# A change to a kernel

A Trainium2 kernel in Tile. Each change is traced through the code before it is run; then its result is given, and at the end why.

## The inputs

From the reference program:

~~~python
D_MODEL = 1024
BATCH = 1
SEQ = 256
DEPTH = 2
D_MIX = D_MODEL
RET_HEADS = 4
RET_HEAD_DIM = 128
RET_WIDTH = RET_HEADS * RET_HEAD_DIM
RET_CHUNK = 128
GDN_HEADS = 4
GDN_HEAD_DIM = 128
GDN_WIDTH = GDN_HEADS * GDN_HEAD_DIM
GDN_CHUNK = 64
CONV_K = 5
D_FF = 2816
MEM_LEN = 256
XATTN_HEADS = 4
XATTN_HEAD_DIM = D_MODEL // XATTN_HEADS
ROPE_BASE = 10000.0
NORM_EPS = 1e-6
N_SUBLAYERS = 4
IN_COLS = 4 * RET_WIDTH + 4 * GDN_WIDTH + 4 * GDN_HEADS
IN_SPLITS = (RET_WIDTH, 2 * RET_WIDTH, 3 * RET_WIDTH, 4 * RET_WIDTH,
             4 * RET_WIDTH + 3 * GDN_WIDTH, 4 * RET_WIDTH + 4 * GDN_WIDTH,
             4 * RET_WIDTH + 4 * GDN_WIDTH + 2 * GDN_HEADS)
DEPTH_2 = 1
SSM_EXPAND = 2
SSM_D_INNER = SSM_EXPAND * D_MODEL
SSM_HEAD_DIM = 64
SSM_N_HEADS = SSM_D_INNER // SSM_HEAD_DIM
SSM_N_GROUPS = 4
SSM_D_STATE = 128
SSM_CONV = 4
SSM_CHUNK = 128
SSM_CONV_DIM = SSM_D_INNER + 2 * SSM_N_GROUPS * SSM_D_STATE
ATT_HEAD_DIM = 128
ATT_HEADS_PER_GROUP = 4
def setup_inputs(seed=0):
    out = dict(first_inputs(seed))
    for name, value in second_inputs(seed + 1).items():
        if name != "x":
            out[name + "_2"] = value
    return out
def setup_inputs(seed=0):
    import zlib
    import numpy as np
    out = dict(_drawn_inputs(seed))
    spreads = {}
    factors = {'gdn_norm': 3.676,
     'norm_mix_2': 3.123,
     'b_gate_2': 22.393,
     'conv_b_2': 8.0,
     'd_skip_2': 30.528,
     'ssm_norm_2': 5.119,
     'norm_ffn_2': 3.335}
    for name, (base, spread) in spreads.items():
        noise = np.random.default_rng([zlib.crc32(name.encode()), seed]).standard_normal(out[name].shape)
        drawn = base * np.exp(spread * noise) if base else spread * noise
        out[name] = __import__('jax').numpy.asarray(drawn.astype(out[name].dtype))
    for name, factor in factors.items():
        out[name] = (out[name] * factor).astype(out[name].dtype)
    return out
~~~

## The kernel

This version passes the check below. Parts that the changes do not touch are left out, as marked.

~~~python
import math
from contextlib import ExitStack
import numpy as np
import concourse.bass as bass
import concourse.tile as tile
from concourse import mybir
from concourse._compat import with_exitstack
F32 = mybir.dt.float32
F32R = mybir.dt.float32r
I32 = mybir.dt.int32
AF = mybir.ActivationFunctionType
ALU = mybir.AluOpType
AX = mybir.AxisListType
P = 128
# ... lines 15 to 53 left out
class Net:
    def __init__(self, ctx, tc, a):
# ... lines 56 to 65 left out
        self.ps = ctx.enter_context(tc.tile_pool(name="ps", bufs=8, space=bass.MemoryType.PSUM))
# ... lines 67 to 79 left out
        self.w2 = None
# ... lines 81 to 93 left out
    def pool(self, ctx, name, bufs):
        return ctx.enter_context(self.tc.tile_pool(name=name, bufs=bufs, reuse_waits="tile"))
    def more_weights(self):
        if self.w2 is None:
            self.w2_stack = ExitStack()
            self.w2 = self.w2_stack.enter_context(self.tc.tile_pool(name="w2", bufs=8, side="right", reuse_waits="tile"))
# ... lines 100 to 104 left out
    def bank(self):
        return self.ps.tile([P, 512], F32, tag="bank", name="bank")
# ... lines 107 to 110 left out
        raw = self.rawp.tile([P, 1024], F32, tag="raw", name="raw")
        pool = pool or self.wp
        hi, lo = into or [pool.tile([P, 1024], F32R, tag=x, name=x) for x in ("hi", "lo")]
# ... lines 114 to 127 left out
        hi, lo = self.rows_unit(w, k0, nk, c0, nc_, pool)
# ... lines 129 to 138 left out
    def split(self, hi, lo, src, scale=1.0):
# ... lines 140 to 183 left out
    def normed(self, src, g, r):
        xg = self.nrm.tile([P, D], F32, tag="xg", name="xg", bufs=2)
        for o, s, gg in zip(self.halves(xg), self.halves(src), self.halves(g)):
            if r is None:
                self.nc.vector.tensor_tensor(o, s, gg, ALU.mult)
            else:
                self.nc.vector.scalar_tensor_tensor(o, s, r, gg, ALU.mult, ALU.mult)
        return xg
    def new_xT(self):
        return (self.xp.tile([P, 8, 256], F32R, tag="xh", name="xh"),
                self.xp.tile([P, 8, 256], F32R, tag="xl", name="xl"))
    def to_xT(self, src, xT, t, k0=0, nk=8, scale=1.0):
        for q in range(0, nk, 4):
            m = min(4, nk - q)
            b = self.bank()
            for i in range(m):
                self.nc.tensor.transpose(b[:, i * P:(i + 1) * P], src[:, (q + i) * P:(q + i + 1) * P], self.ident)
            ix = (slice(None), slice(k0 + q, k0 + q + m), slice(t * P, (t + 1) * P))
            self.split(xT[0][ix], xT[1][ix], b[:, :m * P].rearrange("p (k c) -> p k c", k=m), scale)
    def set_pre(self, t, g, defer):
        pool = self.nc.gpsimd
        r = None if defer else self.rstd(self.halves(self.x[t]), D, pool)
        xg = self.normed(self.x[t], g, r)
        if defer:
            r = self.rstd(self.halves(self.x[t]), D, pool)
            rh, r2 = self.small(1, "rh"), self.small(1, "r2")
            pool.tensor_scalar(rh, r, 0.5, None, ALU.mult)
            self.mark = pool.tensor_scalar(r2, rh, r, None, ALU.mult)
            self.factor[t] = rh, r2
        if t == 0:
            self.xT = None
        def go():
            if self.xT is None:
                self.xT = self.new_xT()
            self.to_xT(xg, self.xT, t)
        self.pre[t] = go
    def take_pre(self, t):
        if self.pre[t]:
            self.pre[t]()
            self.pre[t] = None
    def run_late(self):
        if self.late:
            late, self.late = self.late, None
            late()
    def residual(self, t, acc, gpost, post, gpre, defer):
        V = self.nc.vector
        if gpost is None:
            for xh, s in zip(self.halves(self.x[t]), acc):
                V.tensor_tensor(xh, s, xh, ALU.add)
        else:
            r = self.rstd(acc, D, self.nc.gpsimd)
            hg = self.nrm.tile([P, D], F32, tag="xg", name="hg", bufs=2)
            for o, s, g in zip(self.halves(hg), acc, self.halves(gpost)):
                if post == 1.0:
                    V.tensor_tensor(o, s, g, ALU.mult)
                else:
                    V.scalar_tensor_tensor(o, s, post, g, ALU.mult, ALU.mult)
            for xh, s in zip(self.halves(self.x[t]), self.halves(hg)):
                V.scalar_tensor_tensor(xh, s, r, xh, ALU.mult, ALU.add)
        if gpre is not None:
            self.set_pre(t, gpre, defer)
    def gate_up(self, wg, wu, j, q, pool=None):
        loads = []
        for i, w in enumerate((wg, wu)):
            src = w[q * 256:(q + 1) * 256, j * 256:(j + 1) * 256].rearrange("(k p) f -> p k f", p=P)
            loads.append((lambda r, i=i: r.rearrange("p (k a f) -> p k a f", k=2, a=2)[:, :, i, :], src))
        return self.unit(loads, pool=pool)
    def ffn(self, wg, wu, wd, gpost_src, post, gpre_src, defer, hook=None, final=None):
        nc = self.nc
        with ExitStack() as es:
            early = self.w2 is not None
            w2 = self.more_weights()
            hp = self.pool(es, "hT", 4)
            wk = self.pool(es, "ffw", 2)
            gpost = gpre = None
            gu, dn = {}, {}
            hT = {}
            acc = {}
            pend = []
            cnt = [0]
            last = {}
            factor = self.factor
            rows = []
            def wpool(kind, j):
                cnt[0] += 1
                if kind == "dn" and j > 6 or j == 1:
                    return w2
                return self.wp if j == 10 or cnt[0] % 3 == 0 else w2
            def load_gu(j):
                return [[u.rearrange("p (k a f) -> p k a f", k=2, a=2) for u in self.gate_up(wg, wu, j, q, wpool("gu", j))] for q in range(4)]
            def new_h(j):
                if j not in hT:
                    hT[j] = [hp.tile([P, 2, 256], F32R, tag=n, name=n) for n in ("hh", "hl")]
                return hT[j]
# ... lines 278 to 284 stand in the diff
                bb = b.rearrange("p (a f) -> p a f", a=2)
                ix = slice(t * P, (t + 1) * P)
# ... lines 287 to 294 stand in the diff
                rh, r2 = factor[t]
                last["A"] = nc.scalar.activation(th, b[:, 0:256], AF.Tanh, scale=rh)
                nc.vector.scalar_tensor_tensor(th, th, 1.0, b[:, 0:256], ALU.add, ALU.mult)
                last["V"] = nc.vector.scalar_tensor_tensor(h, th, r2, b[:, 256:512], ALU.mult, ALU.mult)
                def tail():
                    tb = self.bank()
                    for i in range(2):
                        nc.tensor.transpose(tb[:, i * P:(i + 1) * P], h[:, i * P:(i + 1) * P], self.ident)
                    hh, hl = new_h(j)
                    self.split(hh[:, :, ix], hl[:, :, ix], tb[:, :256].rearrange("p (k c) -> p k c", k=2))
                pend.append(tail)
            def factor_rows():
                b = self.bank()
                for t in range(2):
                    nc.tensor.matmul(b[:, t * P:(t + 1) * P], lhsT=self.ones.to_broadcast([P, P]), rhs=diag[t], start=True, stop=True)
                r = wk.tile([P, 256], F32, tag="rows", name="rows", bufs=1)
                nc.scalar.copy(r, b[:, :256])
                return r.unsqueeze(1).to_broadcast([P, 2, 256])
            def by_channels(i, j):
                if j not in gu:
                    gu[j] = load_gu(j)
                b = self.bank()
                bb = b.rearrange("p (a c) -> p a c", a=2)
                xh, xl = xT
                c = slice(i * P, (i + 1) * P)
                for k in range(8):
                    wh, wl = gu[j][k // 2]
                    for a in range(2):
                        self.mm3(bb[:, a], wh[:, k % 2, a, c], wl[:, k % 2, a, c], xh[:, k], xl[:, k], k == 0 and a == 0, k == 7 and a == 1)
                s = wk.tile([P, 2, 256], F32, tag="gu", name="s")
                th = wk.tile([P, 256], F32, tag="th", name="th")
                if not rows:
                    rows.append(factor_rows())
                nc.vector.tensor_tensor(s, bb, rows[0], ALU.mult)
                last["A"] = nc.scalar.activation(th, s[:, 0], AF.Tanh)
                nc.vector.scalar_tensor_tensor(th, th, 1.0, s[:, 0], ALU.add, ALU.mult)
                last["V"] = nc.vector.scalar_tensor_tensor(th, th, 2.0, s[:, 1], ALU.mult, ALU.mult)
                hh, hl = new_h(j)
                self.split(hh[:, i], hl[:, i], th)
            def DN(t, j, qs=(0, 1)):
                if j not in dn:
                    dn[j] = [self.unit_rows(wd, 2 * j + q, 1, 0, D, wpool("dn", j)) for q in range(2)]
                if t not in acc:
                    acc[t] = [self.bank() for _ in range(2)]
                hh, hl = hT[j]
                ix = slice(t * P, (t + 1) * P)
                order = [(q, n) for q in qs for n in range(2)]
                if j == 10:
                    order.sort(key=lambda o: o[1])
                for q, n in order:
                    wh, wl = dn[j][q]
                    c = slice(n * 512, (n + 1) * 512)
                    self.mm3(acc[t][n], hh[:, q, ix], hl[:, q, ix], wh[:, 0, c], wl[:, 0, c],
                             j == 0 and q == 0, j == 10 and q == 1)
            def fin(t):
                self.residual(t, acc[t], gpost, post, gpre, defer)
                if final:
                    final(t)
            gu[0] = load_gu(0)
            if early:
                gu[1] = load_gu(1)
            self.take_pre(0)
            self.fence = self.last
            xT = self.xT
# ... lines 359 to 370 stand in the diff
            for t in range(2):
                diag.append(wk.tile([P, P], F32, tag="dg", name="dg"))
                with self.tc.issue_after(last["V"].ins):
                    nc.vector.tensor_scalar(diag[t], self.ident, factor[t][0], None, ALU.mult)
            DN(0, 1)
            self.fence = []
            for j in range(2, 11):
                by_channels(0, j)
                flush()
                if j == 2:
                    DN(1, 0)
                elif j < 9:
                    DN(0, j - 1)
                by_channels(1, j)
                if j < 8:
                    DN(1, j - 1)
                if hook:
                    with self.tc.issue_after(last["A"].ins), self.tc.issue_after(last["V"].ins):
                        next(hook, None)
                if j == 8:
                    with self.tc.issue_after(last["A"].ins):
                        gpost = None if gpost_src is None else self.gain(gpost_src, nc.scalar)
                        gpre = None if gpre_src is None else self.gain(gpre_src, nc.scalar)
            DN(0, 8)
            DN(0, 9)
            DN(0, 10)
            fin(0)
            DN(1, 7)
            DN(1, 8)
            self.prime()
            DN(1, 9)
            if defer:
                self.take_pre(0)
            DN(1, 10)
            self.late = lambda: fin(1)
    def proj_tokens(self, xT, w, c0, use, n=512, pool=None, between=None):
        u = self.unit_rows(w, 0, 2, c0, n, pool)
        yield
        banks = [self.bank() for _ in range(2)]
        for q in range(4):
            wh, wl = u
            if q < 3:
                u = self.unit_rows(w, 2 * q + 2, 2, c0, n, pool)
            for t in range(2):
                if between and (q, t) == (3, 1):
                    between()
                ix = slice(t * P, (t + 1) * P)
                for k in range(2):
                    kk = 2 * q + k
                    self.mm3(banks[t][:, :n], xT[0][:, kk, ix], xT[1][:, kk, ix], wh[:, k], wl[:, k], kk == 0, kk == 7)
            if q == 3:
                use(banks)
            yield
    def proj_channels(self, xT, w, c0, use, pool=None):
        u = self.unit_rows(w, 0, 4, c0, 256, pool)
        yield
        b = self.bank()
        for q in range(2):
            wh, wl = u
            if q < 1:
                u = self.unit_rows(w, 4, 4, c0, 256, pool)
            for i in range(2):
                c = slice(i * P, (i + 1) * P)
                o = b[:, i * 256:(i + 1) * 256]
                for k in range(4):
                    kk = 4 * q + k
                    self.mm3(o, wh[:, k, c], wl[:, k, c], xT[0][:, kk], xT[1][:, kk], kk == 0 and i == 0, kk == 7 and i == 1)
            if q == 1:
                use(b)
            yield
    def stream(self, items):
        items = [(it + ({},))[:3] for it in items]
        next(items[0][0])
        for i, (gen, n, hooks) in enumerate(items):
            for q in range(n):
                if q == n - 1 and i + 1 < len(items):
                    next(items[i + 1][0])
                next(gen, None)
                if q in hooks:
                    hooks[q]()
                yield
    def run(self, *items):
        for _ in self.stream(items):
# ... lines 454 to 537 left out
    def rotary_tables(self):
        nc, V = self.nc, self.nc.vector
        nc.scalar.dma_start(self.cst1, self.a["consts"][:, C_ONE:C_END])
        once = self.nrm.tile([P, C_ALL - C_END], F32, tag="xg", name="once", bufs=2)
# ... lines 542 to 569 left out
    def mem_xT(self, l):
# ... lines 571 to 573 left out
        for t in range(2):
            m = self.nrm.tile([P, D], F32, tag="xg", name="m", bufs=2)
# ... lines 576 to 592 left out
        raw = cp.tile([P, 8, 16], F32, tag="abr", name="abr")
# ... lines 594 to 609 left out
    def mixer(self, l, mT, vmem, gpre_src):
# ... lines 611 to 613 left out
        with ExitStack() as es:
            bp = self.pool(es, "mix", 1)
            wk = self.pool(es, "mixw", 6)
            ch4 = lambda: bp.tile([P, 1024], F32, tag="ch4", name="ch4", bufs=8)
            xg4 = lambda: self.nrm.tile([P, D], F32, tag="xg", name="xg4", bufs=2)
# ... lines 619 to 665 left out
            def values(n, hooks={}, between=None):
                return (self.proj_tokens(mT, a["xattn_v"][l], n * 512, put_v(n), between=between), 4, hooks)
# ... lines 668 to 717 left out
            def retention():
                qT, kTr, v = ret["rq"], ret["rk"], ret["rv"]
                o = tm(ch4())
                pt = [ch4().rearrange("p (h m c) -> p h m c", h=2, m=2) for _ in range(2)]
# ... lines 722 to 800 left out
            def out_k(t, k, u):
                if t not in acc:
                    acc[t] = [self.bank() for _ in range(2)]
# ... lines 804 to 809 left out
            fill = self.stream([
                values(0, between=lambda: self.take_pre(1)), *qkv(1, {0: s}), *qkv(2, {0: s, 1: s, 3: s}),
# ... lines 812 to 819 left out
            more = lambda n=1: [next(fill, None) for _ in range(n)]
            more(1)
            self.run_late()
            self.take_pre(0)
# ... lines 824 to 867 left out
            def inverse(d):
                near = 0 if d == 0 else P
                first, second = (self.half[0], self.half[1]) if d == 0 else (self.half[1], self.half[0])
                md = bp.tile([P, 16, 4, 2, 2], F32, tag="md", name="md", bufs=2)
# ... lines 872 to 883 left out
                m16 = bp.tile([P, 16, 16], F32, tag="m16", name="m16", bufs=2)
# ... lines 885 to 899 left out
                zd = bp.tile([P, 8, 32], F32, tag="m16", name="zd", bufs=2)
# ... lines 901 to 909 left out
                f = bp.tile([P, 8, 32], F32, tag="md", name="f", bufs=2)
# ... lines 911 to 935 left out
                f = bp.tile([P, 8, 32], F32, tag="md", name="f2", bufs=2)
# ... lines 937 to 957 left out
            Y = [tm(ch4()) for _ in range(2)]
            def solve():
# ... lines 960 to 963 left out
                for n in range(2):
# ... lines 965 to 976 left out
                    for m in range(2):
                        r = [order[d][m] for d in range(2)]
                        if m:
                            bs = [self.bank() for _ in range(2)]
# ... lines 981 to 988 left out
                        bs = [self.bank() for _ in range(2)]
# ... lines 990 to 995 left out
            for _ in solve():
# ... lines 997 to 1017 left out
            for _ in fill:
# ... lines 1019 to 1030 left out
    def cross(self, l, mT, vmem, gpre_src):
        nc, V, A, T = self.nc, self.nc.vector, self.nc.scalar, self.nc.tensor
        a = self.a
        with ExitStack() as es:
# ... lines 1035 to 1045 left out
            for i in range(4):
# ... lines 1047 to 1049 left out
                if i == 1:
                    self.take_pre(0)
                if i == 2:
                    self.take_pre(1)
# ... lines 1054 to 1074 left out
            def trans(h):
# ... lines 1076 to 1080 left out
                pT[h] = wk.tile([P, 2, 256], F32, tag="pT", name="pT", bufs=1)
# ... lines 1082 to 1089 left out
            def out_k(t, k, u):
                if t not in acc:
                    acc[t] = [self.bank() for _ in range(2)]
# ... lines 1093 to 1125 left out
            for k in range(2, 8):
                if k == 7:
                    self.take_pre(0)
# ... lines 1129 to 1137 left out
    def second(self, out):
# ... lines 1139 to 1142 left out
        with ExitStack() as es:
            bp = self.pool(es, "blk", 1)
            wk = self.pool(es, "blkw", 12)
            dp = es.enter_context(self.tc.tile_pool(name="rows", bufs=1, space=bass.MemoryType.DRAM))
# ... lines 1147 to 1165 left out
            def three(which, s):
                us = [self.qkv_unit(which, s, 0)]
                yield
                banks = [self.bank() for _ in range(2)]
# ... lines 1170 to 1177 left out
            def use_three(which, s, banks):
                if which == 2:
                    v = wk.tile([P, 2, 384], F32, tag="v3", name="v3", bufs=1)
# ... lines 1181 to 1188 left out
            def turn(which):
                d = wk.tile([P, 3, 256], F32, tag=f"qk{which}", name="qk", bufs=1)
# ... lines 1191 to 1202 left out
            def bcs(g):
                u = bc_unit(g, 0)
                yield
                bc = wk.tile([P, 2, 256], F32, tag="bc", name="bc", bufs=2)
# ... lines 1207 to 1220 left out
            def xsn(g, i):
                def use(b):
                    if i == 0:
                        res["xsc"] = wk.tile([P, 4, 256], F32, tag="xsc", name="xsc", bufs=1)
                    put_conv(res["xsc"][:, 2 * i:2 * i + 2].rearrange("p a c -> p (a c)"), lambda m: 4 * g + 2 * i + m)(b)
                return self.proj_channels(xT, w, X0 + g * 512 + i * 256, use)
            def turn_xs(g):
                xs = wk.tile([P, 2, 512], F32, tag="xs", name="xs", bufs=1)
# ... lines 1229 to 1234 left out
            def use_z(g):
                def use(banks):
                    sz = two(self.nrm.tile([P, D], F32, tag="xg", name="sz", bufs=2))
# ... lines 1238 to 1357 left out
            def attend(s):
                qT, kT, v = res["q"], res["k"], res["v"]
                sc = 128.0 ** -0.5
                for t in range(2):
                    m = P * (t + 1)
                    sm = wk.tile([P, 768], F32, tag="sm", name="sm", bufs=1)
# ... lines 1364 to 1376 left out
                    pT = wk.tile([P, 768], F32, tag="pT", name="pT", bufs=1)
# ... lines 1378 to 1388 left out
                    o = wk.tile([P, P], F32, tag="oa", name="oa", bufs=2)
# ... lines 1390 to 1395 left out
            def use_gate(n):
                def use(banks):
                    if n == 2:
                        x = wk.tile([P, 4, 256], F32, tag="xsc", name="gx", bufs=1).rearrange("p a c -> p (a c)")
# ... lines 1400 to 1410 left out
            bq, bz = ([self.bank() for _ in range(2)] for _ in range(2))
# ... lines 1412 to 1423 left out
            self.take_pre(0)
# ... lines 1425 to 1434 left out
            self.take_pre(1)
# ... lines 1436 to 1452 left out
            for _ in range(14):
                next(fill)
            for r in range(4):
# ... lines 1456 to 1464 left out
                for c in chains:
                    for _ in c:
                        pass
            for _ in fill:
                pass
            new_acc = lambda: {t: [self.bank() for _ in range(2)] for t in range(2)}
            def gemm(acc, t, lT, us, first, last, by_half=False, between=None, at=0):
# ... lines 1472 to 1475 left out
                for i, (k, n) in enumerate(order):
                    if between and i == len(us) + at:
                        between()
                    hi, lo, kk = lT(k)
                    c = slice(n * 512, (n + 1) * 512)
                    self.mm3(acc[t][n], hi[:, kk, ix], lo[:, kk, ix], us[k][0][:, c], us[k][1][:, c], k == first, k == last)
            load = lambda name, k, into=None: self.rows_unit(a[name][0], k, 1, 0, D, into=into)
            def units(name, ks):
                return {k: load(name, k) for k in ks}
            att = lambda k: (aT[0], aT[1], k)
            us, acc = units("w_att_out_2", range(4)), new_acc()
            for t in range(2):
                gemm(acc, t, att, us, 0, 3)
                for n in range(2):
                    V.scalar_tensor_tensor(gt[2 + n, t], gt[2 + n, t], 1.0, acc[t][n], ALU.add, ALU.mult)
            ssm_ = lambda k: (yT[k // 8][0], yT[k // 8][1], k % 8)
            acc = new_acc()
            flat = lambda pair: [x.rearrange("p a c -> p (a c)") for x in pair]
            two_units = lambda pair: [[x[:, n * D:(n + 1) * D] for x in flat(pair)] for n in range(2)]
            ua = {}
            for k in range(12):
                us = units("w_ssm_out_2", (k,))
                for t in range(2):
                    gemm(acc, t, ssm_, us, 0, 15)
                if k == 6:
                    room = [flat(new_aT()),
                            (wk.tile([P, D], F32R, tag="xs", name="wh", bufs=1), self.gp.tile([P, D], F32R, tag="gain", name="wl")),
                            (bp.tile([P, D], F32R, tag="am", name="wh"), self.nrm.tile([P, D], F32R, tag="xg", name="wl", bufs=2))]
                    ua = {n: load("w_mix_out_2", n, r) for n, r in enumerate(room)}
            us = units("w_ssm_out_2", range(12, 16))
            last_units, xm = self.new_xT(), self.new_xT()
            def take_gt(t):
                for n in range(2):
                    self.to_xT(gt[n, t], xm, t, 4 * n, 4, 0.5)
            for t in range(2):
                gemm(acc, t, ssm_, us, 0, 15, True, (lambda: take_gt(0)) if t else None)
                for n in range(2):
                    V.scalar_tensor_tensor(gt[n, t], gt[n, t], 1.0, acc[t][n], ALU.add, ALU.mult)
                    V.tensor_tensor(gt[n, t], gt[n, t], gt[2 + n, t], ALU.add)
            gpre = self.gain(a["norm_ffn_2"][0:1])
            acc = new_acc()
            mix = lambda k: (xm[0], xm[1], k)
            ua[3] = load("w_mix_out_2", 3)
            for t in range(2):
                if t == 0:
                    self.fence = self.last
                gemm(acc, t, mix, ua, 0, 7, True, None if t else lambda: take_gt(1))
                if t == 0:
                    room = two_units(last_units) + two_units(lay_y())
                    ub = {4 + n: load("w_mix_out_2", 4 + n, r) for n, r in enumerate(room)}
            self.prime()
            gemm(acc, 0, mix, ub, 0, 7, True)
            self.residual(0, acc[0], None, 1.0, gpre, True)
            gemm(acc, 1, mix, ub, 0, 7, True, lambda: self.take_pre(0), 2)
            self.late = lambda: self.residual(1, acc[1], None, 1.0, gpre, True)
STAGES = [f"{n}_{l}" for l in range(2) for n in ("ffn1", "mix", "xat", "ffn2")] + ["blk2_0"]
def build(ctx, tc, a, out, stages=STAGES):
    net = Net(ctx, tc, a)
    nc = tc.nc
    first = ExitStack()
    if not stages[0].startswith("blk2"):
        net.first_block(first)
    idx = {"ffn1": 0, "mix": 1, "xat": 2, "ffn2": 3}
    def deferred(st):
        return st.startswith("ffn")
    def pre_of(st):
        n, l = st.rsplit("_", 1)
        return a["norm_mix_2"][0:1] if n == "blk2" else a["norm_pre"][int(l), idx[n]:idx[n] + 1]
    def setup(l):
        if l == 0:
            net.rotary_tables()
        yield from net.mixer_params(l)
        yield
        yield from net.mem_xT(l)
    if stages[0].startswith("mix"):
        for _ in setup(0):
            pass
    def units_of(st):
        n, l = st.rsplit("_", 1)
        l = int(l)
        if n.startswith("ffn"):
            return [lambda q=q: net.gate_up(a[n + "_gate"][l], a[n + "_up"][l], 0, q) for q in range(4)]
        if n == "mix":
            return [lambda: net.rows_unit(a["xattn_v"][l], 0, 2, 0, 512)]
# ... lines 1560 to 1565 stand in the diff
    g0 = net.bcast(net.gp, pre_of(stages[0]), D, "gain", nc.sync)
    net.stash = [u() for u in units[:2]]
    load_x(1)
    net.stash += [u() for u in units[2:]]
    for t in range(2):
        net.set_pre(t, g0, deferred(stages[0]))
    def final(t):
        r = net.rstd(net.halves(net.x[t]), D)
        o = net.halves(net.normed(net.x[t], net.gfin, None))
        nc.vector.tensor_scalar(o[0], o[0], r, None, ALU.mult)
        nc.scalar.activation(o[1], o[1], AF.Copy, scale=r)
        for n in range(2):
            nc.sync.dma_start(out[0, t * P:(t + 1) * P, n * 512:(n + 1) * 512], o[n])
    lay = None
    for i, st in enumerate(stages):
        n, l = st.rsplit("_", 1)
        l = int(l)
        nxt = pre_of(stages[i + 1]) if i + 1 < len(stages) else None
        net.first_units = units_of(stages[i + 1]) if i + 1 < len(stages) else None
        df = nxt is not None and deferred(stages[i + 1])
        if n in ("mix", "blk2"):
            net.no_more_weights()
        if n == "ffn1":
            net.ffn(a["ffn1_gate"][l], a["ffn1_up"][l], a["ffn1_down"][l], a["norm_post"][l, 0:1], 0.5, nxt, df, setup(l))
        if n == "ffn2":
            net.ffn(a["ffn2_gate"][l], a["ffn2_up"][l], a["ffn2_down"][l], a["norm_post"][l, 3:4], 0.5, nxt, df)
        if n == "mix":
            lay = ExitStack()
            vmem = net.pool(lay, "layer", 1).tile([P, 2, D], F32, tag="vmem", name="vmem")
            net.mixer(l, net.mT, vmem, nxt)
        if n == "xat":
            net.cross(l, net.mT, vmem, nxt)
            lay.close()
            lay = None
    if lay:
        lay.close()
    if not stages[-1].startswith("blk2"):
        net.run_late()
    net.no_more_weights()
    first.close()
    if stages[-1].startswith("blk2"):
        net.first_units = [lambda q=q: net.gate_up(a["w_ffn_gate_2"][0], a["w_ffn_up_2"][0], 0, q) for q in range(4)]
        net.second(out)
        net.gfin = net.gain(a["norm_final_2"].rearrange("(o d) -> o d", o=1))
        net.ffn(a["w_ffn_gate_2"][0], a["w_ffn_up_2"][0], a["w_ffn_down_2"][0], None, 1.0, None, False, None, final)
        net.no_more_weights()
        net.run_late()
        return
    net.no_more_weights()
    for t in range(2):
        nc.sync.dma_start(out[0, t * P:(t + 1) * P, :], net.x[t])
_INS = ["x", "mem", "positions", "norm_pre", "norm_post", "mem_norm", "ffn1_gate", "ffn1_up", "ffn1_down", "w_in",
        "gdn_conv", "ret_log_gamma", "gdn_a_log", "gdn_dt_bias", "gdn_norm", "w_out", "xattn_q", "xattn_k", "xattn_v",
        "xattn_o", "ffn2_gate", "ffn2_up", "ffn2_down", "norm_mix_2", "w_in_2", "b_gate_2", "conv_w_2", "conv_b_2",
        "dt_bias_2", "a_log_2", "d_skip_2", "ssm_norm_2", "w_ssm_out_2", "w_att_out_2", "w_mix_out_2", "norm_ffn_2",
        "w_ffn_gate_2", "w_ffn_up_2", "w_ffn_down_2", "norm_final_2"]
def kernel(**inputs):
    import concourse.bacc as _bacc
    from concourse.bass_utils import run_bass_kernel_spmd as _run
    nc = _bacc.Bacc("TRN2", target_bir_lowering=False, num_devices=1)
    arrays = {n: np.ascontiguousarray(inputs[n]) for n in _INS}
    arrays.update(consts=shape_constants(), rope=rope_tables(), amask=attention_masks())
    arrays = {f"in_{n}_dram": v for n, v in arrays.items()}
    aps = {n[3:-5]: nc.dram_tensor(n, v.shape, mybir.dt.from_np(v.dtype), kind="ExternalInput").ap() for n, v in arrays.items()}
    out = nc.dram_tensor("out_0_dram", (1, 256, D), F32, kind="ExternalOutput").ap()
    with tile.TileContext(nc) as tc:
        with ExitStack() as ctx:
            build(ctx, tc, aps, out)
    r = _run(nc, [arrays], core_ids=[0])
    return r.results[0]["out_0_dram"]
~~~

## The check

Each version is built for the chip and then run in the instruction-level simulator with its race detector on. The run must end, and the outputs must be finite and agree with the reference within bounds. A version can fail by a data race, a semaphore race, a deadlock, NaN or inf, wrong values, a read of memory that it has not written, or a refusal by the build. The simulator fills memory that was never written with NaN and refuses most reads of bytes that still belong to an earlier tile. Tile gives a tile its slot at its first write; tiles of one tag take their slots in the order in which the code first writes them, while other ready work may be reordered; a deadlock over slots is found when the kernel is built. The race detector takes semaphore waits and drains, with what follows from them, as order. Queue order serves between TensorE's matmuls and transposes, except in the row-tile case below; on another engine it does not order a compute instruction's write after an earlier compute instruction's read, whatever the distance. It also counts as data races, when nothing orders them, two engines on one PSUM bank and 32-partition quadrant, reads included; two matmuls from different row tiles of one tiling mode into one bank and quadrant; and two Pool instructions in which different Q7 cores both read or both write the same 16 partitions, the cores being counted from each operand's start partition. A wait on an engine's compute instruction covers its earlier compute instructions. Most reads of SBUF or PSUM bytes last written under another tensor's name are refused, padding included.

## Change 1, to the kernel above

~~~diff
--- before.py
+++ after.py
@@ -278,7 +278,7 @@
             def flush():
                 if pend:
                     pend.pop(0)()
-            def by_tokens(t, j, between=None):
+            def by_tokens(t, j, between={}):
                 if j not in gu:
                     gu[j] = load_gu(j)
                 b = self.bank()
@@ -287,8 +287,8 @@
                 xh, xl = xT
                 for k in range(8):
                     wh, wl = gu[j][k // 2]
-                    if k == 6 and between:
-                        between()
+                    if k in between:
+                        between[k]()
                     self.mm3(bb, xh[:, k, ix], xl[:, k, ix], wh[:, k % 2], wl[:, k % 2], k == 0, k == 7)
                 th = wk.tile([P, 256], F32, tag="th", name="th")
                 h = wk.tile([P, 512], F32, tag="gu", name="h")[:, :256]
@@ -359,12 +359,11 @@
             by_tokens(0, 0)
             done = [last["A"].ins, last["V"].ins]
             self.run_late()
-            by_tokens(0, 1, lambda: self.take_pre(1))
+            by_tokens(0, 1, {4: flush, 6: lambda: self.take_pre(1)})
             self.fence = done
-            flush()
+            DN(0, 0)
             by_tokens(1, 0)
             flush()
-            DN(0, 0)
             by_tokens(1, 1)
             flush()
             diag = []
@@ -1560,6 +1559,12 @@
         if n == "xat":
             return [lambda: net.rows_unit(a["xattn_k"][l], 0, 4, 0, 256)]
         return [lambda q=q: net.qkv_unit(0, 0, q) for q in range(4)]
+    with tc.tile_pool(name="warm", bufs=1) as wm:
+        zero = wm.tile([P, 512], mybir.dt.bfloat16, name="zero")
+        nc.vector.memset(zero, 0.0)
+        b = net.bank()
+        for _ in range(16):
+            nc.tensor.matmul(b, lhsT=zero[:, :P], rhs=zero, start=True, stop=True)
     units = units_of(stages[0])
     load_x = lambda t: nc.sync.dma_start(net.x[t], a["x"][0, t * P:(t + 1) * P, :])
     load_x(0)
~~~

### Trace

1. The hunks in order.
- `by_tokens` takes a dict `between` in place of a callable, and runs `between[k]()` before the matmuls of step k.
- `by_tokens(0, 1, ...)` now runs `flush` at k=4 and `take_pre(1)` at k=6. The `flush` that followed it is gone.
- `DN(0, 0)` moves from after `by_tokens(1, 0)` and its flush to before them. This touches `acc[0]` (2 PSUM banks) and the `dn[0]` weight tiles, tags `hi`/`lo`.
- `build` gains a `warm` pool, a bf16 `zero` [128, 512] (1 KiB per partition), one bank and 16 matmuls.

2. Does any `flush` pop the wrong tail? `pend` by hand: `by_tokens(0,0)` leaves [00]. At k=4 of (0,1) `flush` pops 00. That call then appends 01. `by_tokens(1,0)` gives [01, 10], and its flush pops 01. `by_tokens(1,1)` gives [10, 11], and its flush pops 10. The j=2 `flush` pops 11. `DN(0,0)` reads `hT[0]` columns 0:128, written by tail 00; `DN(0,1)` needs 01 and `DN(1,0)` needs 10. Each is written by then, and `new_h(0)` has filled `hT[0]`.

3. Does the k=4 call disturb the open accumulation in `b`? Tail 00 writes another tile, `tb = self.bank()`, and two live tiles never share a bank. The `has_written` bits that a first matmul clears reach only its own bank, as the Trainium skill's page "PSUM — Partial Sum Buffer" states. The sum in `b` is safe.

4. How many banks are live? Inside `by_tokens(0,1)`: up to 2 of the previous stage's `acc[1]` until `run_late` is consumed, then `b`, `tb`, and two of `to_xT`. That is at most 6 of 8. At `by_tokens(1,0)`: `acc[0]` 2, `b`, and a `tb`. There is room.

5. Tile h(1,0) is the third `gu` tile and needs h(0,0) released by tail 00, which is now earlier in the code. That direction is easier than before.

6. The warm block: `memset` of a bf16 SBUF tile is legal on VectorE. The operands are [128,128] and [128,512] bf16, and the output is 512 fp32, exactly one bank. All 16 matmuls have `start=True` and one full-array tile position, so queue order serves. The bank is never read, so no NaN arises from it. The next user of that bank or of the 1 KiB gets its release wait from Tile. `with` closes the pool before `w2` exists, so the peak does not move.

7. The moved weights come next: which slots does `dn[0]` want? Counting `wpool`: `load_gu(0)` raises `cnt` to 4, although in an `ffn` that `prime` prepared `net.stash` already holds four units made by `net.gate_up(..., 0, q)` with `pool` None, that is from `self.wp`. The body of `unit` is left out; the stash can only serve as `gu[0]`. So there `gu[0]` holds 4 pairs of `wp`. `gu[1]` takes counts 5 to 8, and j==1 sends all four to `w2` (4 of 8). `dn[0]` takes counts 9 and 10: 9 % 3 == 0 gives `wp`, 10 gives `w2`. Thus `dn[0][0]` needs a fifth `wp` pair there while `gu[0]` is live.

8. When is `gu[0]` released? Its last readers are the matmuls of `by_tokens(1, 0)`. Before the change `DN(0,0)` came after them, so a four-slot `wp` sufficed. Now `dn[0][0]` is first written before that use in the code.

9. Could the scheduler simply run `by_tokens(1,0)` first? Its output is a `bank` tile, and tiles of tag `bank` are first written in code order. `acc[0][0]` and `acc[0][1]` come earlier in that order, and their first writes are the q=0 matmuls of `DN(0,0)`, which read `dn[0][0]`. With four `wp` slots the cycle is: `dn[0][0]` waits for a `gu[0]` slot, the slot waits for `by_tokens(1,0)`, its bank waits for `acc[0]`, and `acc[0]` waits for `dn[0][0]`. Free banks do not help, because the order within the tag binds.

10. How many slots has `wp`? The creating line is among those left out, so the total cannot be formed exactly. Printed lines bear on it. The `cnt[0] % 3` rule sends one unit in three to `wp` and two to `w2`, whose `bufs=8`; that share matches 4 against 8. `gu[10]` fills `wp` with four units, `dn` with j > 6 is kept out of it, and `prime` then fills it with four more. Sets of four recur in `second` (`units(..., range(4))`, `range(12, 16)`), with other weights pushed into borrowed rooms. Against that, `ua[3]` together with the four primed units would profit from a fifth slot, though it does not require one.

11. Does space speak for more? One pair costs 8 KiB. `w2` is 64 KiB, `hT` 16, `ffw` about 8, two `xh`/`xl` sets 32, `x` 8, `xg` 8, with `raw`, gains and constants unseen beside them. Out of about 208 KiB this leaves roughly four or five pairs. The estimate leans to four but is not proof.

12. Is the fence affected? `self.fence = done` still precedes the `dn[0]` load, as before. The k=4 flush runs under the earlier `self.fence = self.last`; whether `split` uses it is left out. Both sets are instructions issued earlier, so no backward edge shows. The count sequence and pool choice of later loads are unchanged, since `dn[0]` still comes between `gu[1]` and `gu[2]`.

13. Weighing: data flow, banks and the warm matmuls hold. The one new demand is ten weight pairs live at once, five of them in `wp`. With four slots there, the build meets a slot cycle in an `ffn` that `prime` prepared, before any simulation. With five or more the version passes, the riskiest access being `DN(0,0)` on `hT[0]`, covered by the k=4 `flush`. The forecast is a deadlock over slots, with real doubt because the pool line is not printed.

Verdict before the run: it deadlocks (chance of passing: 42 in 100).

### Result

The version deadlocked.

~~~text
DeadlockException: Deadlock detected!
Tile hi_5893 (needed by I-5896, InstActivation from kernel.py::120) is waiting for a slot of tag 'hi' (without tag= or offset=, a tile's tag is its name) of pool 'wts' (bufs=4); all of that tag's slots are held by hi_5591, hi_5600, hi_5609, hi_5618.
Tile hi_6036 (needed by I-6040, InstActivation from kernel.py::120) is waiting for a slot of tag 'hi' (without tag= or offset=, a tile's tag is its name) of pool 'w2' (bufs=8); all of that tag's slots are held by hi_5732, hi_5741, hi_5750, hi_5759, hi_5901, hi_5999, hi_6007, hi_6027.
Tile raw_6214 (needed by I-6217, InstDMACopy from kernel.py::115) is waiting for a slot of tag 'raw' (without tag= or offset=, a tile's tag is its name) of pool 'raw' (bufs=4); all of that tag's slots are held by raw_5892, raw_6035, raw_6044, raw_6053.
If the tiles on a line above must be live at the same time, raise bufs= for their tag or give some of them another tag.
  line 1636, in kernel: with tile.TileContext(nc) as tc:
~~~

## Trying a fix

Steps 7 to 9 found it: hi_5893 is dn[0][0], refused by wts (bufs=4) because gu[0] holds hi_5591 to hi_5618. The w2 and raw lines likely follow from that block. Sending dn[0] wholly to w2 supplies the slot and keeps the early DN(0, 0).

~~~diff
--- before.py
+++ after.py
@@ -267,5 +267,5 @@
             def wpool(kind, j):
                 cnt[0] += 1
-                if kind == "dn" and j > 6 or j == 1:
+                if kind == "dn" and (j == 0 or j > 6) or j == 1:
                     return w2
                 return self.wp if j == 10 or cnt[0] % 3 == 0 else w2
~~~

Before by_tokens(1, 0), w2 holds gu[1] and dn[0], six of eight pairs. dn[1] makes eight; gu[2] then takes slots that by_tokens(1, 1) has released, so live pairs there come to seven. The count still rises per unit, so later choices stay, and no space is added. The remaining risk is a fault the deadlock hid, in the left-out fence or split code or in the warm block; it weighs little. Chance of passing: 87 in 100.

The patched version passed the check.

The run confirms that moving `dn[0][0]` to `w2` ends the deadlock; the patched version was not run on a chip. That the four 'wts' holders are `gu[0]` rests on the left-out body of `unit`, though the try states it flatly. The patch cures the fault for the check and keeps every hunk of the change. It gives up one free `w2` pair while `dn[0]` lives. The warm block and the k=4 `flush` were not tested alone.

## Why change 1 failed

The deciding rule is the one stated with the check: tiles of one tag are first written in the order in which the code writes them. A free bank therefore cannot let `by_tokens(1, 0)` go ahead of `acc[0]`. Before the change `DN(0, 0)` stood after `by_tokens(1, 0)` and its `flush`, so the matmuls that release `gu[0]` never waited on a `dn[0]` load.

On a chip. The build stops while the instructions are being ordered, so no program exists and nothing reaches a chip.

The trace in hindsight. The forecast was right, and by the real cause. Steps 7 to 9 decided it, and for an `ffn` that `prime` prepared they hold. Steps 10 and 11 estimated the size of `wp` from printed uses and a partial space sum, and the message settles that doubt at four. Step 7's reading that the stash serves as `gu[0]` rested on the left-out body of `unit`; the message and the passing run fit it. The trace named no second fault, and the patched version passes with the same warm block, the k=4 `flush` and the moved `DN(0, 0)`.

To carry over. When a consumer is moved ahead of the last reader of another set of tiles, recount which pool each of its operands draws from and whether that pool has a slot left while the set is live. Then check whether first-write order in a shared tag, here the PSUM banks, stops the scheduler from running the releasing work first.
